# A change to a kernel

A Trainium2 kernel in raw Bass. Each change is traced through the code before it is run; then its result is given, and at the end why.

## The inputs

From the reference program:

~~~python
D_MODEL = 1024
BATCH = 1
SEQ = 256
DEPTH = 2
CHUNK = 64
WINDOW = 128
WINDOW_CHUNKS = WINDOW // CHUNK
EPS = 1e-6
NEG_INF = -1e30
N_Q_HEADS = 8
N_KV_HEADS = 2
HEAD_DIM = 64
ATTN_WIDTH = N_Q_HEADS * HEAD_DIM
KV_WIDTH = N_KV_HEADS * HEAD_DIM
GLA_HEADS = 4
GLA_WIDTH = D_MODEL - ATTN_WIDTH
GLA_HEAD_V = GLA_WIDTH // GLA_HEADS
GLA_KEY_WIDTH = GLA_WIDTH // 2
GLA_HEAD_K = GLA_KEY_WIDTH // GLA_HEADS
GATE_RANK = 16
GATE_TAU = 16.0
D_FF = 2816
IN_COLS = ATTN_WIDTH + 2 * KV_WIDTH + 2 * GLA_KEY_WIDTH + GLA_WIDTH + GATE_RANK + GLA_WIDTH
kernel_name = "hymba_swa_sink_gla_macaron"
_drawn_inputs = setup_inputs
def setup_inputs(seed: int = 0) -> dict:
    key = jax.random.key(seed)
    ks = jax.random.split(key, 24)
    nrm = lambda k, shape, scale: jax.random.normal(k, shape, jnp.float32) * scale
    gain = lambda k, shape: 1.0 + 0.02 * jax.random.normal(k, shape, jnp.float32)
    L, D, F = DEPTH, D_MODEL, D_FF
    return {
        "x": jax.random.normal(ks[0], (BATCH, SEQ, D), jnp.float32),
        "ffn1_norm": gain(ks[1], (L, D)),
        "ffn1_w_gate": nrm(ks[2], (L, D, F), D ** -0.5),
        "ffn1_w_up": nrm(ks[3], (L, D, F), D ** -0.5),
        "ffn1_w_down": nrm(ks[4], (L, F, D), F ** -0.5),
        "mix_norm": gain(ks[5], (L, D)),
        "w_in": nrm(ks[6], (L, D, IN_COLS), D ** -0.5),
        "attn_sinks": nrm(ks[7], (L, N_Q_HEADS), 0.5),
        "attn_out_norm": gain(ks[8], (L, ATTN_WIDTH)),
        "gla_gate_up": nrm(ks[9], (L, GATE_RANK, GLA_KEY_WIDTH), GATE_RANK ** -0.5),
        "gla_gate_bias": nrm(ks[10], (L, GLA_KEY_WIDTH), 0.1),
        "gla_out_norm": gain(ks[11], (L, GLA_HEAD_V)),
        "w_out": nrm(ks[12], (L, D, D), D ** -0.5),
        "ffn2_norm": gain(ks[13], (L, D)),
        "ffn2_w_gate": nrm(ks[14], (L, D, F), D ** -0.5),
        "ffn2_w_up": nrm(ks[15], (L, D, F), D ** -0.5),
        "ffn2_w_down": nrm(ks[16], (L, F, D), F ** -0.5),
        "final_norm": gain(ks[17], (D,)),
    }
def setup_inputs(seed=0):
    import zlib
    import numpy as np
    out = dict(_drawn_inputs(seed))
    spreads = {}
    factors = {'ffn1_norm': 3.634,
     'attn_out_norm': 13.384,
     'gla_gate_bias': 2.728,
     'gla_out_norm': 20.429,
     'ffn2_norm': 6.114,
     'final_norm': 8.248,
     'attn_sinks': 4.845}
    for name, (base, spread) in spreads.items():
        noise = np.random.default_rng([zlib.crc32(name.encode()), seed]).standard_normal(out[name].shape)
        drawn = base * np.exp(spread * noise) if base else spread * noise
        out[name] = __import__('jax').numpy.asarray(drawn.astype(out[name].dtype))
    for name, factor in factors.items():
        out[name] = (out[name] * factor).astype(out[name].dtype)
    return out
~~~

## The kernel

This version passes the check below. Parts that the changes do not touch are left out, as marked.

~~~python
from contextlib import ExitStack
import concourse.bass as bass
from concourse import mybir
F32 = mybir.dt.float32
F32R = mybir.dt.float32r
I32 = mybir.dt.int32
ALU = mybir.AluOpType
ACT = mybir.ActivationFunctionType
AX = mybir.AxisListType
P = 128
SEQ = 256
D = 1024
DEPTH = 2
KT = D // P
TT = SEQ // P
FF = 2816
UC = 256
GROUPS = FF // UC
FT = UC // P
CHUNK = 64
NCH = SEQ // CHUNK
HEADS = 8
HD = 64
GH = 4
DK = 64
RANK = 16
TAU = 16.0
EPS = 1e-6
SLOT = KT * UC
WIDE = UC + RANK
C_Q, C_K = 0, 512
C_QG, C_KG, C_VG, C_RG = 768, 1024, 1280, 1808
G_MIX, G_FFN2, G_NEXT = 0, KT, 2 * KT
G_ATT = 3 * KT
G_BIAS = G_ATT + 4
G_GLA = G_BIAS + 2
G_SINK = G_GLA + 1
G_UP = G_SINK + HEADS
NPAR = G_UP + 256
SEEN = 320
K_DIST, K_MASK, K_ID = 0, SEEN, SEEN + P
NCST = K_ID + P
FU = 3 * GROUPS
MU = 15
LU = 2 * FU + MU
FFN_TURN = (0, (FU + MU) // 3)
MIX_TURN = FU // 3
TURNS = LU // 3
FIRST = [(0,), (1,), (2, 3), (4, 5), (6, 7)]
LAST = len(FIRST) - 1
QUEUED = 2
WO_K = [(0,), (1,), (2, 3), (4,), (5,), (6, 7)]
WIDTH = [SLOT, KT * WIDE] + [SLOT] * 7 + [D * len(ks) for ks in WO_K]
(M_KV, M_V1, M_Q0, M_Q1, M_QG, M_KG, M_V0, M_R0, M_R1, M_WO) = range(10)
PAIRED = [M_Q0, M_Q1, M_WO, M_WO + 1, M_WO + 2]
STEP = 32
STACK = 3 * STEP
BLOCKS = ((1, 64, 192), (0, 256, 128))
ST = 1
WARM = 11
SETS = 6
KEEP = 10
ENDS = [(0, 2), (2, 4), (4, 5), (5, 6), (6, 8)]
RS = 8
MAGIC = float(0x5F3759DF)
def head(s):
    return s // 2 + 4 * (s % 2)
def trunk(nc, xt, par_d, gain0_d, cst_d, fg, fu, fd, w_in, w_out, out):
    ctx = ExitStack()
    with ctx:
        def sb(name, shape, dt=F32):
            return ctx.enter_context(nc.sbuf_tensor(name, shape, dt))
        def sem(name):
            return ctx.enter_context(nc.semaphore(name))
# ... lines 75 to 123 left out
        S = sb("S", [P, HEADS, 3 * P])
        PT = sb("PT", [P, HEADS, 3 * P])
# ... lines 126 to 128 left out
        L = sb("L", [P, HEADS, 2])
# ... lines 130 to 132 left out
        AT = sb("AT", [P, 8, P])
# ... lines 134 to 139 left out
        def o_tile(tt, h):
            return ps[1 + h % 2][:, tt * UC + h // 2 * P:tt * UC + (h // 2 + 1) * P]
# ... lines 142 to 144 left out
        ps = [ctx.enter_context(nc.psum_tensor(f"ps{i}", [P, 512], F32)) for i in range(8)]
        acc = [ps[4 + i][:, :].rearrange("p (m t) -> p m t", m=2) for i in range(4)]
        def tiles(bank):
            return ps[bank][:, :].rearrange("p (m t) -> p m t", m=2)
        def split_views(slot, width, halves):
            r, h, lo = raw[:, slot, 0:width], whi[:, slot, 0:width], wlo[:, slot, 0:width]
            if halves:
                r = r.rearrange("p (h n c) -> p h n c", h=2, c=HD)
                h, lo = (w.rearrange("p (n h c) -> p h n c", h=2, c=HD) for w in (h, lo))
            return r, h, lo
        ident = cst[:, K_ID:K_ID + P]
        dist = cst[:, K_DIST:K_DIST + SEEN]
        mask = cst[:, K_MASK:K_MASK + P].bitcast(I32)
# ... lines 158 to 186 left out
        ss_done = sem("ss_done")
        rs_step = sem("rs_step")
# ... lines 189 to 195 left out
        s_up, up_step = sem("up_loaded"), sem("up_step")
        vt_ps, va_ev, logit_ps = sem("vt_ps"), sem("va_ev"), sem("logit_ps")
        z_ev, gate_act, lg_done, la_done, b_done, bd_done = (
            sem(n) for n in ("z_ev", "gate_act", "lg_done", "la_done", "b_done", "bd_done"))
        eb_done, enb_done, eend_done = sem("eb_done"), sem("enb_done"), sem("eend_done")
        qg_ev, qe_done, kg_ev, ke_done, kend_done = (
            sem(n) for n in ("qg_ev", "qe_done", "kg_ev", "ke_done", "kend_done"))
        sc_ps, S_ev, max_done, soft_step, nm_done, ds_done = (
            sem(n) for n in ("sc_ps", "S_ev", "max_done", "soft_step", "nm_done", "ds_done"))
        exp_done, es_done, inv_step, pn_done = (
            sem(n) for n in ("exp_done", "es_done", "inv_step", "pn_done"))
        ket_ps, ket_ev, pt_ps, pt_ev, pv_ps, at_ev = (
            sem(n) for n in ("ket_ps", "ket_ev", "pt_ps", "pt_ev", "pv_ps", "at_ev"))
        v_ev, A_ps, A_ev, upd_ps, st_done = (sem(n) for n in ("v_ev", "A_ps", "A_ev", "upd_ps", "st_done"))
        sg_done, o_ps, og_done, og_ps = (sem(n) for n in ("sg_done", "o_ps", "og_done", "og_ps"))
        asq_done, asum_done, ass_done, rA_ps = (
            sem(n) for n in ("asq_done", "asum_done", "ass_done", "rA_ps"))
        osq_done = sem("osq_done")
        am_done, mhi_done, mlo_done = sem("am_done"), sem("mhi_done"), sem("mlo_done")
        scaled_done = sem("scaled_done")
        s_fin = [sem(f"fin{p}") for p in range(len(ENDS))]
        s_out = sem("stored")
        block = ctx.enter_context(nc.Block())
        def first_piece(q, u, ks, signal):
            w, c = ((fg[0], 0), (fu[0], 0), (fg[0], UC), (fu[0], UC))[u]
            q.dma_start(raw[:, u % 3, ks[0] * UC:(ks[-1] + 1) * UC].rearrange("p (k c) -> p k c", k=len(ks)),
                        w[0, ks[0] * P:(ks[-1] + 1) * P, c:c + UC].rearrange("(k p) c -> p k c", p=P)
                        ).then_inc(signal, 16)
        @block.sync
        def _(sp):
            def load(slot, turn, src, width, shape):
                sp.wait_ge(lo_done, 3 * turn + slot - 2)
                sp.sem_inc(waits_met, 1)
                dst = raw[:, slot, 0:width]
                if shape:
                    dst = dst.rearrange(*shape[0], **shape[1])
                sp.dma_start(dst, src).then_inc(loaded[slot], 16)
            by_k = (("p (k c) -> p k c",), dict(k=KT))
            by_f = (("p (k c) -> p k c",), dict(k=FT))
            def up_unit(w, l, g):
                return w[bass.ds(l, 1), :, bass.ds(g * UC, UC)].rearrange("a (k p) c -> p (a k) c", p=P)
            def down_unit(w, l, g):
                return w[bass.ds(l, 1), bass.ds(g * UC, UC), :].rearrange("a (k p) c -> p (a k) c", p=P)
            def group0(f, l, turn):
                load(0, turn, up_unit(fg[f], l, 0), SLOT, by_k)
                load(1, turn, up_unit(fu[f], l, 0), SLOT, by_k)
            def group(f, l, g, turn):
                load(2, turn + g - 1, up_unit(fg[f], l, g), SLOT, by_k)
                load(0, turn + g, up_unit(fu[f], l, g), SLOT, by_k)
                load(1, turn + g, down_unit(fd[f], l, g - 1), SLOT, by_f)
            sp.dma_start(gain0[:, :], gain0_d).then_inc(s_gain0, 16)
            for p, ks in enumerate(FIRST):
                sp.dma_start(resid[:, ks[0]:ks[-1] + 1, :], xt[:, ks[0]:ks[-1] + 1, :]).then_inc(s_x[p], 16)
                for u in range(3):
                    if u or p >= QUEUED:
                        first_piece(sp, u, ks, s_piece[u][p])
            sp.dma_start(cst[:, :], cst_d).then_inc(s_cst, 16)
            for p in range(KT // 2):
                if p + 1 < LAST:
                    sp.wait_ge(lo_piece, 3 * (p + 1) + 1)
                else:
                    sp.wait_ge(lo_done, 1)
                sp.sem_inc(waits_met, 1)
                first_piece(sp, 3, (2 * p, 2 * p + 1), s_fourth[p])
            for l in range(DEPTH):
                t0 = l * TURNS
                if l:
                    load(0, t0 + 1, up_unit(fu[0], l, 1), SLOT, by_k)
                load(1, t0 + 1, down_unit(fd[0], l, 0), SLOT, by_f)
                sp.wait_ge(xlo_done, KT * (3 * l + 1))
                sp.sem_inc(waits_met, 1)
                sp.dma_start(par[:, :], par_d[bass.ds(l, 1), :, :].rearrange("a p n -> p (a n)")).then_inc(s_par, 16)
                if l:
                    sp.wait_ge(up_step, 2 * l)
                else:
                    sp.wait_ge(s_set, SETS)
                sp.sem_inc(waits_met, 1)
                for n in range(3):
                    sp.dma_start(up32[n * STEP:n * STEP + RANK, :], par_d[bass.ds(l, 1), 0:RANK, G_UP:G_UP + 256].rearrange(
                        "a p n -> p (a n)")).then_inc(s_up, 16)
                with sp.Fori(2, GROUPS) as g:
                    group(0, l, g, t0)
                load(2, t0 + GROUPS - 1, down_unit(fd[0], l, GROUPS - 1), SLOT, by_f)
                tm = t0 + MIX_TURN
                wi = w_in[bass.ds(l, 1), :, :].rearrange("a (k p) c -> p (a k) c", p=P)
                cols = {M_KV: C_K, M_V1: C_VG + UC, M_QG: C_QG, M_KG: C_KG, M_V0: C_VG,
                        M_R0: C_RG, M_R1: C_RG + UC}
                for i in range(MU):
                    if i in cols:
                        n = WIDTH[i] // KT
                        src, shape = wi[:, :, cols[i]:cols[i] + n], by_k
                    elif i in PAIRED:
                        if i in (M_Q0, M_Q1):
                            c = C_Q + (i - M_Q0) * P
                            dst = raw[:, i % 3, 0:SLOT].rearrange("p (h k c) -> p h k c", h=2, k=KT)
                            halves = [(dst[:, h], wi[:, :, c + h * 4 * HD:c + h * 4 * HD + P]) for h in range(2)]
                        else:
                            ks = WO_K[i - M_WO]
                            wo = w_out[bass.ds(l, 1), 0:512, :].rearrange("a (h j p) c -> h p (a j) c", h=2, p=HD)
                            halves = [(raw[HD * h:HD * h + HD, i % 3, 0:WIDTH[i]].rearrange(
                                "p (k c) -> p k c", k=len(ks)), wo[h, :, ks[0]:ks[-1] + 1, :]) for h in range(2)]
                        sp.wait_ge(lo_done, 3 * (tm + i // 3) + i % 3 - 2)
                        sp.sem_inc(waits_met, 1)
                        sp.dma_start(*halves[0]).then_inc(half_loaded[i % 3], 16)
                        sp.dma_start(*halves[1]).then_inc(loaded[i % 3], 16)
                        continue
                    else:
                        ks = WO_K[i - M_WO]
                        shape = (("p (k c) -> p k c",), dict(k=len(ks)))
                        src = w_out[bass.ds(l, 1), ks[0] * P:(ks[-1] + 1) * P, :].rearrange(
                            "a (k p) c -> p (a k) c", p=P)
                    load(i % 3, tm + i // 3, src, WIDTH[i], shape)
                t1 = t0 + FFN_TURN[1]
                group0(1, l, t1)
                with sp.Fori(1, GROUPS) as g:
                    group(1, l, g, t1)
                load(2, t1 + GROUPS - 1, down_unit(fd[1], l, GROUPS - 1), SLOT, by_f)
                if l < DEPTH - 1:
                    group0(0, l + 1, t0 + TURNS)
                    load(2, t0 + TURNS, up_unit(fg[0], l + 1, 1), SLOT, by_k)
            for n in (0, 1, 3):
                a, b = ENDS[n]
                sp.wait_ge(s_fin[n], 1)
                sp.dma_start(out[:, a:b, :], sq[:, a:b, :]).then_inc(s_out, 16)
            sp.wait_ge(s_out, 16 * len(ENDS))
        @block.tensor
        def _(pe):
            def three(o, w_hi, w_lo, x_hi, x_lo, start, stop):
                pe.matmul(o, w_hi, x_hi, start=start, stop=False, skip_group_check=True)
                pe.matmul(o, w_hi, x_lo, start=False, stop=False, skip_group_check=True)
                return pe.matmul(o, w_lo, x_hi, start=False, stop=stop, skip_group_check=True)
            def split_ready(slot, turn):
                pe.wait_ge(lo_done, 3 * turn + slot + 1)
            def weights(slot, k, per, a, n):
                return (whi[:, slot, k * per + a:k * per + a + n], wlo[:, slot, k * per + a:k * per + a + n])
            def sum_of(m, alone):
                return tiles(2)[:, 0, :] if alone and m == KT - 1 else acc[m // 2][:, m % 2, :]
            def up_tile(o, slot, ft):
                for k in range(KT):
                    w_hi, w_lo = weights(slot, k, UC, ft * P, P)
                    last = three(o, w_hi, w_lo, xhi[:, k, :], xlo[:, k, :], k == 0, k == KT - 1)
                return last
            def up(slot, turn, bank):
                split_ready(slot, turn)
                for ft in range(FT):
                    last = up_tile(tiles(bank)[:, ft, :], slot, ft)
                last.then_inc(unit_done, 1)
            def down(slot, turn, hb, first, alone=False, halves=False):
                if halves:
                    pe.wait_ge(half_split, 1)
                else:
                    split_ready(slot, turn)
                for ft in range(FT):
                    if halves and ft:
                        split_ready(slot, turn)
                    for m in range(KT):
                        w_hi, w_lo = weights(slot, ft, D, m * P, P)
                        last = three(sum_of(m, alone), w_hi, w_lo, hhi[hb][:, ft, :], hlo[hb][:, ft, :],
                                     first and ft == 0 and (m % 2 == 0 or (alone and m == KT - 1)), False)
                last.then_inc(unit_done, 1)
            def finish(slot, turn, per_k, x_hi, x_lo):
                split_ready(slot, turn)
                for m in range(KT):
                    for n, (h, lo) in enumerate(zip(x_hi, x_lo)):
                        w_hi, w_lo = weights(slot, n, per_k, m * P, P)
                        last = three(sum_of(m, False), w_hi, w_lo, h, lo, False, n == len(x_hi) - 1)
                    if m == KT - 1:
                        last.then_inc(unit_done, 1)
                    elif m % 2:
                        last.then_inc(acc_pair, 1)
            def finish_two(turn, grp):
                def add(m, slot, ft, stop=False):
                    w_hi, w_lo = weights(slot, ft, D, m * P, P)
                    return three(sum_of(m, True), w_hi, w_lo, hhi[slot - 1][:, ft, :], hlo[slot - 1][:, ft, :], False, stop)
                split_ready(1, turn)
                for m in range(KT):
                    add(m, 1, 0)
                for ms in ((0, 1), (2, 3), (4, 5), (6,), (7,)):
                    for m in ms:
                        last = add(m, 1, 1)
                    if ms[0] == 0:
                        pe.wait_ge(hlo_done, grp + GROUPS)
                        split_ready(2, turn)
                    elif ms[0] == KT - 1:
                        last.then_inc(unit_done, 1)
                    for m in ms:
                        add(m, 2, 0)
                        last = add(m, 2, 1, stop=True)
                    last.then_inc(unit_done if ms[0] == KT - 1 else acc_pair, 1)
            def square_sums(v):
                pe.wait_ge(sqsum_done, v + 1)
                for t in range(TT):
                    last = pe.matmul(ps[3][:, t:t + 1], sqsum[:, t * P:(t + 1) * P], ones[:, 0:1],
                                     start=True, stop=True, skip_group_check=True)
                last.then_inc(ss_done, 1)
            def spread(o, call, y, n):
                pe.wait_ge(rs_step, RS * (call + 1))
                for i in range(n):
                    last = pe.transpose(o[i // 4][:, i % 4 * P:(i % 4 + 1) * P], y[:, i:i + 1].to_broadcast([P, P]), ident)
                return last
            def half_rows(bank, a=0):
                pe.transpose(ps[bank][:, a:a + HD], ident[0:HD, :], ident[0:HD, 0:HD])
            def spread_r(call, y):
                spread([ps[3][:, 256:512]], call, y, TT).then_inc(rb_ps, 1)
            def up_pairs(bank, slot, v):
                for p in range(KT // 2):
                    for ft in range(FT):
                        for k in (2 * p, 2 * p + 1):
                            if ft == 0:
                                pe.wait_ge(xlo_done, KT * v + k + 1)
                            w_hi, w_lo = weights(slot, k, UC, ft * P, P)
                            last = three(tiles(bank)[:, ft, :], w_hi, w_lo, xhi[:, k, :], xlo[:, k, :],
                                         k == 0 and ft == 0, k == KT - 1)
                last.then_inc(unit_done, 1)
            def piece_hi(u, p, bank):
                if p < LAST:
                    pe.wait_ge(hi_piece, 3 * p + u + 1)
                else:
                    pe.wait_ge(hi_done, u + 1)
                for k in FIRST[p]:
                    for ft in range(FT):
                        pe.matmul(tiles(bank)[:, ft, :], weights(u, k, UC, ft * P, P)[0], xhi[:, k, :],
                                  start=k == 0 and ft == 0, stop=False, skip_group_check=True)
            def piece_lo(u, p, bank):
                for k in FIRST[p]:
                    pe.wait_ge(xlo_done, k + 1)
                    for ft in range(FT):
                        pe.matmul(tiles(bank)[:, ft, :], weights(u, k, UC, ft * P, P)[0], xlo[:, k, :],
                                  start=False, stop=False, skip_group_check=True)
                if p < LAST:
                    pe.wait_ge(lo_piece, 3 * p + u + 1)
                else:
                    split_ready(u, 0)
                for k in FIRST[p]:
                    for ft in range(FT):
                        last = pe.matmul(tiles(bank)[:, ft, :], weights(u, k, UC, ft * P, P)[1], xhi[:, k, :],
                                         start=False, stop=k == KT - 1, skip_group_check=True)
                if p == LAST:
                    last.then_inc(unit_done, 1)
                elif u == 0:
                    last.then_inc(first_free, 1)
            def first_units():
                for p in range(len(FIRST)):
                    piece_hi(0, p, 2)
                    if p < 2:
                        piece_hi(1, p, 7)
                    piece_lo(0, p, 2)
                    if p == LAST:
                        square_sums(0)
                    if p >= 2:
                        piece_hi(1, p, 7)
                    piece_hi(2, p, 0)
                    piece_lo(1, p, 7)
                    if p == LAST:
                        pe.wait_ge(s_cst, 16)
                        spread_r(0, rs_y)
                        half_rows(5)
                    piece_lo(2, p, 0)
                for p in range(KT // 2):
                    if p < KT // 2 - 1:
                        pe.wait_ge(lo_piece, 3 * LAST + p + 1)
                    else:
                        split_ready(0, 1)
                    for ft in range(FT):
                        for k in (2 * p, 2 * p + 1):
                            w_hi, w_lo = weights(0, k, UC, ft * P, P)
                            last = three(tiles(1)[:, ft, :], w_hi, w_lo, xhi[:, k, :], xlo[:, k, :],
                                         k == 0 and ft == 0, k == KT - 1)
                last.then_inc(unit_done, 1)
            def begin_ffn(v, t):
                split_ready(0, t)
                up_pairs(2, 0, v)
                split_ready(1, t)
                pe.wait_ge(resid_up, 4 * (v + 1))
                up_tile(tiles(7)[:, 0, :], 1, 0)
                square_sums(v)
                up_tile(tiles(7)[:, 1, :], 1, 1).then_inc(unit_done, 1)
            def ffn(f, l):
                t = l * TURNS + FFN_TURN[f]
                v = 3 * l + 2 * f
                grp = (2 * l + f) * GROUPS
                if l == 0 and f == 0:
                    first_units()
                else:
                    split_ready(2, t)
                    up_tile(tiles(0)[:, 0, :], 2, 0)
                    spread_r(5 * l + 4 * f, rs_y)
                    half_rows(1)
                    up_tile(tiles(0)[:, 1, :], 2, 1).then_inc(unit_done, 1)
                    up(0, t + 1, 1)
                pe.wait_ge(hlo_done, grp + 1)
                if f:
                    pe.wait_ge(resid_up, 4 * (3 * l + 3))
                else:
                    pe.wait_ge(resid_up, 4 * (3 * l + 1))
                alone = f == 1 and l == DEPTH - 1
                down(1, t + 1, 0, True, alone, l == 0 and f == 0)
                with pe.Fori(2, GROUPS - alone) as g:
                    pe.wait_ge(a_done, grp + g)
                    up(2, t + g - 1, 0)
                    pe.wait_ge(u_done, grp + g)
                    up(0, t + g, 1)
                    pe.wait_ge(hlo_done, grp + g)
                    down(1, t + g, 0, False, alone)
                if alone:
                    g = GROUPS - 1
                    pe.wait_ge(a_done, grp + g)
                    up(2, t + g - 1, 0)
                    pe.wait_ge(u_done, grp + g)
                    up(0, t + g, 1)
                    pe.wait_ge(hlo_done, grp + g)
                    finish_two(t + g, grp)
                    return
                pe.wait_ge(hlo_done, grp + GROUPS)
                finish(2, t + GROUPS - 1, D, [hhi[1][:, i, :] for i in range(FT)],
                       [hlo[1][:, i, :] for i in range(FT)])
            def project(i, t, o, between=None):
                slot, turn = i % 3, t + i // 3
                split_ready(slot, turn)
                for ft in range(FT):
                    last = up_tile(o[:, ft, :], slot, ft)
                    if ft == 0 and between:
                        between()
                last.then_inc(unit_done, 1)
            def project_tokens(i, t, outs, between=None):
                slot, turn = i % 3, t + i // 3
                split_ready(slot, turn)
                per = WIDTH[i] // KT
                for tt in range(TT):
                    for k in range(KT):
                        w_hi, w_lo = weights(slot, k, per, 0, per)
                        x = slice(tt * P, (tt + 1) * P)
                        last = three(outs[tt], xhi[:, k, x], xlo[:, k, x], w_hi, w_lo, k == 0, k == KT - 1)
                    if tt == 0 and between:
                        between()
                last.then_inc(unit_done, 1)
            def scores(s, l):
                j, b, bank = s // 2, HD * (s % 2), 4 + s % 4
                if s >= 4:
                    pe.wait_ge(S_ev, HEADS * l + s - 3)
                for t, a, n in BLOCKS:
                    last_key = (t + 1) * P
                    last = pe.matmul(ps[bank][:, a:a + n], qT[b:b + HD, j, t * P:(t + 1) * P],
                                     kv[b:b + HD, 0, last_key - n:last_key],
                                     start=True, stop=True, skip_group_check=True)
                last.then_inc(sc_ps, 1)
            def turn_probs(s, l):
                bank = 5 + s % 3
                pe.wait_ge(pn_done, HEADS * l + s + 1)
                if s < 3:
                    pe.wait_ge(S_ev, HEADS * (l + 1))
                else:
                    pe.wait_ge(pt_ev, HEADS * l + s - 2)
                for b in range(3):
                    last = pe.transpose(ps[bank][:, b * P:(b + 1) * P], S[:, s, b * P:(b + 1) * P], ident)
                last.then_inc(pt_ps, 1)
            def mix(l):
                t = l * TURNS + MIX_TURN
                v = 3 * l + 1
                ev = l + 1
                split_ready(0, t)
                up_pairs(0, 0, v)
                project_tokens(M_V1, t, [ps[1][:, 0:WIDE], ps[2][:, 0:WIDE]], lambda: square_sums(v))
                pe.wait_ge(resid_up, 4 * (v + 1))
                spread_r(5 * l + 1, rcol)
                def rank_tokens():
                    pe.wait_ge(rb_done, v + 1)
                    pe.wait_ge(lr_hi, 2 * ev)
                    pe.wait_ge(lr_lo, ev)
                    for tt in range(TT):
                        last = pe.transpose(ps[3][0:STACK, tt * P:(tt + 1) * P], lr_tok[:, tt, :], ident)
                    last.then_inc(lr_ps, 1)
                project(M_Q0, t, tiles(7), rank_tokens)
                pe.wait_ge(kv_ev, ev)
                pe.wait_ge(lr_ev, ev)
                for tt in range(TT):
                    last = pe.transpose(ps[3][:, tt * P:(tt + 1) * P], kv[:, 1, tt * P:(tt + 1) * P], ident)
                last.then_inc(vt_ps, 1)
                pe.wait_ge(up_step, 2 * ev)
                for j in range(2):
                    last = pe.matmul(tiles(4)[:, j, :], up_w[:, j * P:(j + 1) * P], glr[:, :],
                                     start=True, stop=True, skip_group_check=True)
                last.then_inc(logit_ps, 1)
                project(M_Q1, t, tiles(0))
                pe.wait_ge(q_ev, 2 * l + 1)
                pe.wait_ge(z_ev, 2 * ev)
                for s in range(4):
                    scores(s, l)
                pe.wait_ge(v_ev, 4 * l + 2)
                project(M_QG, t, tiles(1))
                pe.wait_ge(q_ev, 2 * l + 2)
                for s in range(4, HEADS):
                    scores(s, l)
                project(M_KG, t, tiles(2))
                project_tokens(M_V0, t, [ps[0][:, 0:UC], ps[0][:, UC:2 * UC]])
                pe.wait_ge(va_ev, ev)
                pe.wait_ge(S_ev, HEADS * ev)
                pe.wait_ge(ke_done, ev)
                pe.wait_ge(qe_done, ev)
                for j in range(2):
                    for tt in range(TT):
                        for h in (2 * j, 2 * j + 1):
                            b, c = DK * (h % 2), (2 * j + tt) * P
                            last = pe.matmul(ps[3 + h % 2][:, c:c + P], ke[b:b + DK, j, tt * P:(tt + 1) * P],
                                             qe[b:b + DK, j, tt * P:(tt + 1) * P],
                                             start=True, stop=True, skip_group_check=True)
                            if j == 1 and tt == TT - 1:
                                last.then_inc(A_ps, 1)
                pe.wait_ge(qg_ev, ev)
                pe.wait_ge(kend_done, ev)
                for j in range(2):
                    for tt in range(TT):
                        last = pe.transpose(ps[1][:, (2 * j + tt) * P:(2 * j + tt + 1) * P],
                                            kend[:, j, tt * P:(tt + 1) * P], ident)
                last.then_inc(ket_ps, 1)
                for s in range(HEADS):
                    turn_probs(s, l)
                for j in range(4):
                    bank = (7, 5)[j // 2]
                    pe.wait_ge(pt_ev, HEADS * l + max(2 * j + 2, (6, 7)[j // 2]))
                    for s in (2 * j, 2 * j + 1):
                        b = HD * (s % 2)
                        o = tiles(bank)[b:b + HD, j % 2, :]
                        pe.matmul(o[:, 0:P], va[:, 0, b:b + HD], PT[:, s, 2 * P:3 * P],
                                  start=True, stop=True, skip_group_check=True)
                        pe.matmul(o[:, P:2 * P], va[:, 0, b:b + HD], PT[:, s, 0:P],
                                  start=True, stop=False, skip_group_check=True)
                        last = pe.matmul(o[:, P:2 * P], va[:, 1, b:b + HD], PT[:, s, P:2 * P],
                                         start=False, stop=True, skip_group_check=True)
                    if j % 2:
                        last.then_inc(pv_ps, 1)
                pe.wait_ge(ket_ev, ev)
                pe.wait_ge(v_ev, 4 * ev)
                pe.wait_ge(pt_ev, HEADS * ev)
                pe.sem_inc(waits_met, 1)
                for c in range(3):
                    if c == 1:
                        pe.wait_ge(A_ev, 2 * ev)
                        pe.sem_inc(waits_met, 1)
                    for h in range(GH):
                        j, b, r = h // 2, DK * (h % 2), CHUNK * (c % 2)
                        o = ps[(6, 4, 6)[c]][b:b + DK, (c // 2 * 2 + j) * P:(c // 2 * 2 + j + 1) * P]
                        last = pe.matmul(o, ket[r:r + CHUNK, 2 * j + c // 2, b:b + DK],
                                         vg[r:r + CHUNK, c // 2, h * P:(h + 1) * P],
                                         start=True, stop=True, skip_group_check=True)
                last.then_inc(upd_ps, 1)
                def attention_sums():
                    pe.wait_ge(asum_done, ev)
                    for tt in range(TT):
                        last = pe.matmul(ps[3][:, tt:tt + 1], sqsum_a[:, tt * P:(tt + 1) * P], ones[:, 0:1],
                                         start=True, stop=True, skip_group_check=True)
                    last.then_inc(ass_done, 1)
                project_tokens(M_R0, t, [ps[0][:, 0:UC], ps[0][:, UC:2 * UC]], attention_sums)
                pe.wait_ge(kg_ev, ev)
                for tt in range(TT):
                    for h in range(GH):
                        pe.matmul(o_tile(tt, h), AT[:, 4 * (h % 2) + 2 * (h // 2) + tt, :], vg[:, tt, h * P:(h + 1) * P],
                                  start=tt == 0 and h < 2, stop=False, skip_group_check=True)
                spread([ps[3][:, 256:512]], 5 * l + 2, rs_y, TT).then_inc(rA_ps, 1)
                pe.wait_ge(st_done, 5 * ev)
                for c in range(1, NCH):
                    for h in range(GH):
                        j, b, r = h // 2, DK * (h % 2), CHUNK * (c % 2)
                        last = pe.matmul(o_tile(c // 2, h)[r:r + CHUNK, :], qe[b:b + DK, j, c * CHUNK:(c + 1) * CHUNK],
                                         Sta[b:b + DK, c - 1, j, :], start=False, stop=True, skip_group_check=True)
                        if c == NCH - 1 and h >= 2:
                            last.then_inc(o_ps, 1)
                pe.wait_ge(sg_done, 4 * l + 2)
                project_tokens(M_R1, t, [ps[0][:, 0:UC], ps[0][:, UC:2 * UC]])
                pe.wait_ge(at_ev, 2 * ev)
                for i in range(M_WO, MU - 1):
                    slot, turn = i % 3, t + i // 3
                    split_ready(slot, turn)
                    ks = WO_K[i - M_WO]
                    if ks[0] < 4:
                        pe.wait_ge(mlo_done, 4 * l + 1 + ks[0] // 2)
                    else:
                        pe.wait_ge(mlo_done, 4 * l + 3)
                    for n, k in enumerate(ks):
                        for m in range(KT):
                            w_hi, w_lo = weights(slot, n, D, m * P, P)
                            last = three(acc[m // 2][:, m % 2, :], w_hi, w_lo, mixhi[k], mixlo[k],
                                         k == 0 and m % 2 == 0, False)
                    last.then_inc(unit_done, 1)
                    if i == M_WO + 1:
                        pe.wait_ge(og_done, 2 * ev)
                        for h in range(GH):
                            for tt in range(TT):
                                last = pe.transpose(ps[3 * (h // 2)][:, (h % 2 * TT + tt) * P:(h % 2 * TT + tt + 1) * P],
                                                    o_tok[:, tt, h * P:(h + 1) * P], ident)
                            if h % 2:
                                last.then_inc(og_ps, 1)
                        half_rows(1)
                pe.wait_ge(mlo_done, 4 * ev)
                i, ks = MU - 1, WO_K[-1]
# ... lines 691 to 703 left out
            def column_sums(squares, first=False, last=False):
                for t in range(TT):
                    done = pe.matmul(ps[3][:, t:t + 1], squares[:, t * P:(t + 1) * P], ones[:, 0:1],
                                     start=first and t == 0, stop=last, skip_group_check=True)
                return done
            def tile_sums(m, **flags):
                pe.wait_ge(sq_done, 2 * (3 * DEPTH - 1) + m - 2)
                return column_sums(sq[:, m, :], **flags)
# ... lines 712 to 715 left out
            for _ in range(KEEP):
                pe.transpose(ps[1][:, 0:P], ident, ident)
            spread_r(5 * DEPTH, rs_y)
            spread([ps[0]], 5 * DEPTH, rs_y, TT).then_inc(rb_ps, 1)
        @block.scalar
        def _(act):
            def split_hi(slot, turn, width=SLOT, halves=False):
                act.wait_ge(loaded[slot], 16 * (turn if slot else turn - 1))
                act.wait_ge(unit_done, ST + 3 * turn + slot - 2)
                r, h, _ = split_views(slot, width, halves)
                nc.scalar.activation(h, r, ACT.Copy).then_inc(hi_done, 1)
            def first_hi(u, p):
                act.wait_ge(s_piece[u][p], 16)
                c = slice(FIRST[p][0] * UC, (FIRST[p][-1] + 1) * UC)
                nc.scalar.activation(whi[:, u, c], raw[:, u, c], ACT.Copy
                                     ).then_inc(hi_piece if p < LAST else hi_done, 1)
            def fourth_hi(p):
                act.wait_ge(s_fourth[p], 16)
                if p + 1 < LAST:
                    act.wait_ge(first_free, p + 2)
                else:
                    act.wait_ge(unit_done, ST + 1)
                c = slice(2 * p * UC, (2 * p + 2) * UC)
                nc.scalar.activation(whi[:, 0, c], raw[:, 0, c], ACT.Copy
                                     ).then_inc(hi_piece if p < KT // 2 - 1 else hi_done, 1)
            def half_hi(ft):
                act.wait_ge(loaded[1], 16)
                act.wait_ge(unit_done, ST + 2)
                c = slice(ft * D, (ft + 1) * D)
                nc.scalar.activation(whi[:, 1, c], raw[:, 1, c], ACT.Copy).then_inc(hi_done if ft else half_up, 1)
            def gains(v, gain):
                for p in range(KT // 2):
                    act.wait_ge(resid_up, 4 * v + p + 1)
                    for m in (2 * p, 2 * p + 1):
                        nc.scalar.activation(xhi[:, m, :], resid[:, m, :], ACT.Copy,
                                             scale=gain[:, m:m + 1]).then_inc(xhi_done, 1)
            def squares():
                for half in range(2):
                    four = slice(4 * half, 4 * half + 4)
                    nc.scalar.activation(sq[:, four, :], resid[:, four, :], ACT.Square).then_inc(sq_done, 1)
            def silu(n):
                act.wait_ge(a_done, n + 1)
                nc.scalar.activation(s32[:, :, :], a32[:, :, :], ACT.Silu).then_inc(silu_done, 1)
            def h_hi(hb, n, turn=None):
                act.wait_ge(h_done, n + 1)
                if turn is not None:
                    act.wait_ge(unit_done, ST + 3 * turn + 2)
                nc.scalar.activation(hhi[hb][:, :, :], h32[:, :, :], ACT.Copy).then_inc(hhi_done, 1)
            def ffn(f, l, after):
                t = l * TURNS + FFN_TURN[f]
                grp = (2 * l + f) * GROUPS
                if l or f:
                    split_hi(0, t + 1)
                    split_hi(1, t + 1)
                    silu(grp)
                    h_hi(0, grp)
                else:
                    silu(0)
                    half_hi(0)
                    h_hi(0, 0)
                    half_hi(1)
                with act.Fori(1, GROUPS - 1) as g:
                    split_hi(2, t + g)
                    silu(grp + g)
                    split_hi(0, t + g + 1)
                    h_hi(0, grp + g, t + g)
                    split_hi(1, t + g + 1)
                g = GROUPS - 1
                split_hi(2, t + g)
                silu(grp + g)
                h_hi(1, grp + g)
                after()
# ... lines 788 to 790 left out
                def split_mix(i):
                    if i in PAIRED:
                        in_slot = [u for u in PAIRED if u % 3 == i % 3]
                        act.wait_ge(half_loaded[i % 3], 16 * (len(in_slot) * l + in_slot.index(i) + 1))
                    split_hi(i % 3, t + i // 3, WIDTH[i], halves=i in (M_Q0, M_Q1))
                def v_out(i, outs):
                    act.wait_ge(unit_done, ST + 3 * t + i + 1)
                    h = UC * (i == M_V1)
                    for tt in range(TT):
                        nc.scalar.activation(vg[:, tt, h:h + UC], outs[tt], ACT.Copy, scale=rcol[:, tt:tt + 1]
                                             ).then_inc(v_ev, 1)
# ... lines 802 to 831 left out
                def exps(half):
                    act.wait_ge(nm_done, 2 * l + half + 1)
                    for s in range(4 * half, 4 * half + 4):
                        for tt, a, n in BLOCKS:
                            e = nc.scalar.activation(S[:, s, a:a + n], S[:, s, a:a + n], ACT.Exp,
                                                     bias=nm[:, s, tt:tt + 1], accum_out=L[:, s, tt:tt + 1])
                        e.then_inc(exp_done, 1)
                    act.wait_ge(ds_done, 2 * l + half + 1)
                    nc.scalar.activation(es[:, 4 * half:4 * half + 4, :], ds[:, 4 * half:4 * half + 4, :],
                                         ACT.Exp).then_inc(es_done, 1)
                def probs_out(s):
                    act.wait_ge(pt_ps, HEADS * l + s + 1)
                    nc.scalar.copy(PT[:, s, :], ps[5 + s % 3][:, 0:3 * P]).then_inc(pt_ev, 1)
# ... lines 845 to 861 left out
                def gate_out(i):
                    act.wait_ge(unit_done, ST + 3 * t + i + 1)
                    c = UC * (i == M_R1)
                    for tt in range(TT):
                        nc.scalar.activation(sg_tok[:, tt, c:c + UC], ps[0][:, tt * UC:(tt + 1) * UC], ACT.Silu,
                                             scale=rcol[:, tt:tt + 1]).then_inc(sg_done, 1)
# ... lines 868 to 907 left out
                def to_mixer():
                    split_hi(0, t0 + MIX_TURN, WIDTH[0])
                    split_hi(1, t0 + MIX_TURN, WIDTH[1])
                    act.wait_ge(s_par, 16 * (l + 1))
                    gains(3 * l + 1, par[:, G_MIX:G_MIX + KT])
# ... lines 913 to 920 left out
                def to_next():
                    if l < DEPTH - 1:
                        split_hi(0, t0 + TURNS)
                        split_hi(1, t0 + TURNS)
                        gains(3 * l + 3, par[:, G_NEXT:G_NEXT + KT])
                        split_hi(2, t0 + TURNS)
                        squares()
                ffn(1, l, to_next)
            v = 3 * DEPTH
            def scaled(m):
                nc.scalar.activation(work[:, m, :], resid[:, m, :], ACT.Copy,
                                     scale=par[:, G_NEXT + m:G_NEXT + m + 1]).then_inc(scaled_done, 1)
# ... lines 933 to 945 left out
        def _(dve):
            def split_lo(slot, turn, width=SLOT, halves=False):
                dve.wait_ge(hi_done, 3 * turn + slot + 1)
                r, h, lo = split_views(slot, width, halves)
                nc.vector.tensor_tensor(lo, r, h.bitcast(F32), ALU.subtract).then_inc(lo_done, 1)
            def gain_lo(v, m, gain):
                dve.wait_ge(xhi_done, KT * v + m + 1)
                nc.vector.scalar_tensor_tensor(out=xlo[:, m, :], in0=resid[:, m, :], scalar=gain[:, m:m + 1],
                                               in1=xhi[:, m, :].bitcast(F32), op0=ALU.mult, op1=ALU.subtract
                                               ).then_inc(xlo_done, 1)
            def first_lo(u, p):
                if p < LAST:
                    dve.wait_ge(hi_piece, 3 * p + u + 1)
                else:
                    dve.wait_ge(hi_done, u + 1)
                c = slice(FIRST[p][0] * UC, (FIRST[p][-1] + 1) * UC)
                nc.vector.tensor_tensor(wlo[:, u, c], raw[:, u, c], whi[:, u, c].bitcast(F32), ALU.subtract
                                        ).then_inc(lo_piece if p < LAST else lo_done, 1)
            def fourth_lo(p):
                if p < KT // 2 - 1:
                    dve.wait_ge(hi_piece, 3 * LAST + p + 1)
                else:
                    dve.wait_ge(hi_done, 4)
                c = slice(2 * p * UC, (2 * p + 2) * UC)
                nc.vector.tensor_tensor(wlo[:, 0, c], raw[:, 0, c], whi[:, 0, c].bitcast(F32), ALU.subtract
                                        ).then_inc(lo_piece if p < KT // 2 - 1 else lo_done, 1)
            def half_lo(ft):
                if ft:
                    dve.wait_ge(hi_done, 5)
                else:
                    dve.wait_ge(half_up, 1)
                c = slice(ft * D, (ft + 1) * D)
                nc.vector.tensor_tensor(wlo[:, 1, c], raw[:, 1, c], whi[:, 1, c].bitcast(F32), ALU.subtract
                                        ).then_inc(lo_done if ft else half_split, 1)
# ... lines 980 to 996 left out
                def then(k, ins):
                    ins.then_inc(rs_step, 1)
                    if k < RS:
                        dve.wait_ge(rs_step, base + k)
# ... lines 1001 to 1013 left out
            def add_eps(o, x, y, count):
                return nc.vector.scalar_tensor_tensor(out=o, in0=x, scalar=EPS * count / P, in1=y,
                                                      op0=ALU.add, op1=ALU.add)
            def norm_r(v, call, y):
                dve.wait_ge(ss_done, v + 1)
                rsqrt(call, ps[3][:, 0:TT], TT, D, y[:, 0:TT])
            def flat(a, b):
                return sq[:, a:b, :].rearrange("p m t -> p (m t)")
            def sum_squares(v, steps):
                dve.wait_ge(sq_done, 2 * v)
                nc.vector.tensor_tensor(flat(0, 4), flat(0, 4), flat(4, 8), ALU.add).then_inc(sum_step, 1)
                dve.wait_ge(sum_step, steps + 1)
                nc.vector.tensor_tensor(flat(0, 2), flat(0, 2), flat(2, 4), ALU.add).then_inc(sum_step, 1)
                dve.wait_ge(sum_step, steps + 2)
                add_eps(sqsum[:, :], sq[:, 0, :], sq[:, 1, :], D).then_inc(sqsum_done, 1)
            def norm_b(v):
                dve.wait_ge(rb_ps, v + 1)
                nc.vector.tensor_copy(rB[:, :], ps[3][:, 256:512]).then_inc(rb_done, 1)
            def r_tiles(n):
                return rB[:, :].unsqueeze(1).to_broadcast([P, n, SEQ])
            def gate_out(n, unit, bank=0):
                dve.wait_ge(unit_done, ST + unit + 1)
                nc.vector.tensor_tensor(a32[:, :, :], tiles(bank), r_tiles(2), ALU.mult).then_inc(a_done, 1)
            def up_out(n, unit, bank=1):
                dve.wait_ge(unit_done, ST + unit + 1)
                nc.vector.tensor_tensor(u32[:, :, :], tiles(bank), r_tiles(2), ALU.mult).then_inc(u_done, 1)
                dve.wait_ge(u_done, n + 1)
                dve.wait_ge(silu_done, n + 1)
                nc.vector.tensor_tensor(h32[:, :, :], s32[:, :, :], u32[:, :, :], ALU.mult).then_inc(h_done, 1)
            def h_lo(hb, n):
                dve.wait_ge(hhi_done, n + 1)
                nc.vector.tensor_tensor(hlo[hb][:, :, :], h32[:, :, :], hhi[hb][:, :, :].bitcast(F32),
                                        ALU.subtract).then_inc(hlo_done, 1)
            def stacked_weights(l):
                dve.wait_ge(s_up, 48 * (l + 1))
                if l:
                    dve.wait_ge(logit_ps, l)
                nc.vector.tensor_copy(up_w[:, :], up32[:, :]).then_inc(up_step, 1)
                dve.wait_ge(up_step, 2 * l + 1)
                low = slice(2 * STEP, STACK)
                nc.vector.tensor_tensor(up_w[low, :], up32[low, :], up_w[low, :].bitcast(F32),
                                        ALU.subtract).then_inc(up_step, 1)
            def ffn(f, l, v, after):
                t = l * TURNS + FFN_TURN[f]
                grp = (2 * l + f) * GROUPS
                if l or f:
                    norm_r(v, 5 * l + 4 * f, rs_y)
                    split_lo(0, t + 1)
                    norm_b(v)
                    dve.wait_ge(rb_done, v + 1)
                    gate_out(grp, 3 * t, 2)
                    up_out(grp, 3 * t + 1, 7)
                    split_lo(1, t + 1)
                    h_lo(0, grp)
                else:
                    fourth_lo(0)
                    norm_r(0, 0, rs_y)
                    fourth_lo(1)
                    norm_b(0)
                    dve.wait_ge(rb_done, 1)
                    gate_out(0, 0, 2)
                    fourth_lo(2)
                    up_out(0, 1, 7)
                    fourth_lo(3)
                    h_lo(0, 0)
                    half_lo(0)
                    half_lo(1)
                with dve.Fori(1, GROUPS - 1) as g:
                    split_lo(2, t + g)
                    gate_out(grp + g, 3 * (t + g) - 1)
                    split_lo(0, t + g + 1)
                    up_out(grp + g, 3 * (t + g))
                    h_lo(0, grp + g)
                    split_lo(1, t + g + 1)
                g = GROUPS - 1
                split_lo(2, t + g)
                gate_out(grp + g, 3 * (t + g) - 1)
                up_out(grp + g, 3 * (t + g))
                h_lo(1, grp + g)
                if f == 0:
                    stacked_weights(l)
                after()
            def mix(l):
# ... lines 1097 to 1099 left out
                def split_mix(i):
                    split_lo(i % 3, t + i // 3, WIDTH[i], halves=i in (M_Q0, M_Q1))
                def done(i):
                    dve.wait_ge(unit_done, ST + 3 * t + i + 1)
# ... lines 1104 to 1119 left out
                nc.vector.tensor_copy(glr[:, :], ps[3][0:STACK, 0:SEQ]).then_inc(lr_ev, 1)
                def q_out(half, bank):
                    nc.vector.scalar_tensor_tensor(out=qT[:, 2 * half:2 * half + 2, :], in0=tiles(bank),
                                                   scalar=HD ** -0.5, in1=r_tiles(2), op0=ALU.mult, op1=ALU.mult
                                                   ).then_inc(q_ev, 1)
                done(M_Q0)
# ... lines 1126 to 1129 left out
                def biased(s):
                    dve.wait_ge(sc_ps, HEADS * l + s + 1)
                    nc.vector.scalar_tensor_tensor(out=S[:, s, 64:384], in0=dist, scalar=2.0 ** -(head(s) + 1),
                                                   in1=ps[4 + s % 4][:, 64:384], op0=ALU.mult, op1=ALU.add
                                                   ).then_inc(S_ev, 1)
# ... lines 1135 to 1290 left out
                def to_mixer():
                    split_lo(0, t0 + MIX_TURN, WIDTH[0])
                    dve.wait_ge(s_par, 16 * (l + 1))
                    residual(3 * l + 1, 3 * (t0 + MIX_TURN) - 1, 0.5, par[:, G_MIX:G_MIX + KT])
                    split_lo(1, t0 + MIX_TURN, WIDTH[1])
                def to_next():
                    if l < DEPTH - 1:
                        split_lo(0, t0 + TURNS)
                        residual(3 * l + 3, 3 * (t0 + TURNS) - 1, 0.5, par[:, G_NEXT:G_NEXT + KT])
                        split_lo(1, t0 + TURNS)
                        sum_squares(3 * l + 3, 7 * l + 8)
                        split_lo(2, t0 + TURNS)
# ... lines 1303 to 1310 left out
            v = 3 * DEPTH
            def last_residual(a, b, bank):
                x = resid[:, a:b, :]
                nc.vector.scalar_tensor_tensor(out=x, in0=tiles(bank)[:, 0:b - a, :], scalar=0.5, in1=x,
                                               op0=ALU.mult, op1=ALU.add).then_inc(resid_up, 1)
            for p in range(3):
# ... lines 1317 to 1337 left out
            def add(o, a, b):
                return nc.gpsimd.tensor_tensor(o, a, b, ALU.add)
            def flat(a, b):
                return sq[:, a:b, :].rearrange("p m t -> p (m t)")
# ... lines 1342 to 1352 left out
def _layouts(a):
    import numpy as np
    def tiles(g):
        return np.ascontiguousarray(g.reshape(-1, P).T)
    x = np.ascontiguousarray(a["x"][0].T.reshape(KT, P, SEQ).transpose(1, 0, 2))
    par = np.zeros((DEPTH, P, NPAR), np.float32)
    for l in range(DEPTH):
        par[l, :, G_MIX:G_MIX + KT] = tiles(a["mix_norm"][l])
        par[l, :, G_FFN2:G_FFN2 + KT] = tiles(a["ffn2_norm"][l])
        par[l, :, G_NEXT:G_NEXT + KT] = tiles(a["ffn1_norm"][l + 1] if l + 1 < DEPTH else a["final_norm"])
        att = a["attn_out_norm"][l].reshape(2, 4, HD)
        par[l, :, G_ATT:G_ATT + 4] = att.transpose(0, 2, 1).reshape(P, 4)
        par[l, :, G_BIAS:G_BIAS + 2] = tiles(a["gla_gate_bias"][l])
# ... lines 1366 to 1382 left out
def kernel(**inputs):
# ... lines 1384 to 1393 left out
    ap = {n: nc.dram_tensor(f"in_{n}", v.shape, F32, kind="ExternalInput").ap() for n, v in arrays.items()}
    out = nc.dram_tensor("out_x", (P, KT, SEQ), F32, kind="ExternalOutput").ap()
# ... lines 1396 to 1401 left out
~~~

## The check

Each version is built for the chip and then run in the instruction-level simulator with its race detector on. The run must end, and the outputs must be finite and agree with the reference within bounds. A version can fail by a data race, a semaphore race, a deadlock, NaN or inf, wrong values, a read of memory that it has not written, or a refusal by the build. The simulator fills memory that was never written with NaN and refuses most reads of bytes that still belong to an earlier tile. The race detector takes semaphore waits and drains, with what follows from them, as order. Queue order serves between TensorE's matmuls and transposes, except in the row-tile case below; on another engine it does not order a compute instruction's write after an earlier compute instruction's read, whatever the distance. It also counts as data races, when nothing orders them, two engines on one PSUM bank and 32-partition quadrant, reads included; two matmuls from different row tiles of one tiling mode into one bank and quadrant; and two Pool instructions in which different Q7 cores both read or both write the same 16 partitions, the cores being counted from each operand's start partition. A wait on an engine's compute instruction covers its earlier compute instructions. Most reads of SBUF or PSUM bytes last written under another tensor's name are refused, padding included.

## Change 1, to the kernel above

~~~diff
--- before.py
+++ after.py
@@ -469,6 +469,7 @@
                 pe.wait_ge(resid_up, 4 * (v + 1))
                 up_tile(tiles(7)[:, 0, :], 1, 0)
                 square_sums(v)
+                half_rows(3, 256)
                 up_tile(tiles(7)[:, 1, :], 1, 1).then_inc(unit_done, 1)
             def ffn(f, l):
                 t = l * TURNS + FFN_TURN[f]
@@ -480,7 +481,6 @@
                     split_ready(2, t)
                     up_tile(tiles(0)[:, 0, :], 2, 0)
                     spread_r(5 * l + 4 * f, rs_y)
-                    half_rows(1)
                     up_tile(tiles(0)[:, 1, :], 2, 1).then_inc(unit_done, 1)
                     up(0, t + 1, 1)
                 pe.wait_ge(hlo_done, grp + 1)
~~~

### Trace

1. Hunk by hunk.
   - Hunk 1, in `begin_ffn`: adds `half_rows(3, 256)` between `square_sums(v)` and the second `up_tile` into bank 7. It writes `ps[3][:, 256:320]` and reads `ident[0:HD, :]` and `ident[0:HD, 0:HD]`. It has no wait and no increment.
   - Hunk 2, in `ffn`, the `else` branch: removes `half_rows(1)`, which wrote `ps[1][:, 0:64]`. It also had no wait and no increment.

2. Legality of the new instruction. `half_rows` is `pe.transpose(ps[bank][:, a:a + HD], ident[0:HD, :], ident[0:HD, 0:HD])`. The input is 64 partitions by 128, and the output is 128 partitions by 64 fp32 columns. Columns 256 to 319 lie inside the 512 of bank 3, and the output is in PSUM. Both operands start at partition 0, as in the existing calls. `ident` is part of `cst`; PE waited `s_cst` at 16 in `first_units`, long before any `begin_ffn`. The operands are sound.

3. The removed block. Does anything depend on `half_rows(1)`? After it, `up(0, t + 1, 1)` starts both tiles of bank 1 with `k == 0` as start, so the 64 columns were overwritten anyway. No wait leaves with it. The removal costs no order and no data.

4. When does the added line run? `ffn` for `l or f` starts PE at `split_ready(2, t)`, while DVE takes unit 0 from bank 2 and unit 1 from bank 7 (`gate_out(grp, 3 * t, 2)`, `up_out(grp, 3 * t + 1, 7)`). Those are exactly the units `begin_ffn` makes, so it must run before each later FFN. Its calls are in lines left out. Take l = 1, f = 0: v = 3, t = 30 (FU = 33, MU = 15, LU = 81, TURNS = 27, so t is in fact 27; corrected in step 5).

5. With t = 27 and v = 3, PE runs `up_pairs(2, 0, 3)`, `up_tile(tiles(7)[:, 0, :], 1, 0)`, then `square_sums(3)`. That waits `sqsum_done` at 4, writes `ps[3][:, 0:1]` and `ps[3][:, 1:2]`, and its last matmul does `last.then_inc(ss_done, 1)`, making 4. The new transpose is next in the queue and writes bank 3, all 128 partitions, hence all four quadrants.

6. Who reads bank 3 then? DVE: `norm_r(v, call, y)` does `dve.wait_ge(ss_done, v + 1)`, which is 4, and calls `rsqrt(call, ps[3][:, 0:TT], ...)`. The body of `rsqrt` is partly left out, but `ps[3][:, 0:2]` is its input, so the read falls after that wait. Columns 0:2 and 256:320 do not overlap. Does that save it? No: the Trainium skill's PSUM page makes a TensorE write and a VectorE read of one bank and quadrant a collision even with disjoint columns.

7. Is the transpose ordered before the read? The wait on `ss_done` covers the square-sum matmuls and what precedes them, not the later transpose. The next PE increment after it is `up_tile(tiles(7)[:, 1, :], 1, 1).then_inc(unit_done, 1)`, to ST + 3*27 + 2 = 84. On DVE, `to_next` ends with `sum_squares`, then `split_lo(2, t0 + TURNS)`, which waits on `hi_done`. ACT's `split_hi(2, 27)` waits `unit_done` at ST + 81 = 82, met before the new transpose. `norm_r` then comes first in DVE's `ffn`; the first DVE wait on unit_done 84 is in `up_out(grp, 3 * t + 1, 7)`, after the read.

8. Is the read ordered before the transpose? PE would have to wait for DVE. `square_sums` waits only `sqsum_done`, which precedes the read. The wait that closes this for ordinary writers of columns 256:512 is in `spread`: `pe.wait_ge(rs_step, RS * (call + 1))`, after the rsqrt steps. It sits in `ffn`, later than the new line, which skips it.

9. Other readers. `norm_b` copies `ps[3][:, 256:512]` only after `rb_ps`, which follows `spread_r`; that rewrites columns 256:511 later in PE order, so values stay right. Columns 0:2 keep their data, since a transpose clears only written-bits elsewhere in the bank. No value fault, and no wait count changes, so neither deadlock nor a semaphore race arises.

10. Weighing. The one fault is the unordered PE write against DVE's read of bank 3, in every `begin_ffn`. Neither direction has a covering wait, so it holds on every schedule and does not depend on timing margins. The forecast is a data race, a PSUM bank conflict on `ps[3]`.

Verdict before the run: it fails with a data race (chance of passing: 4 in 100).

### Result

The version failed with a data race.

~~~text
PsumBankConflict: PSUM bank conflict (core 0): DVE READ(ps3) and the earlier PE WRITE(ps3) both use PSUM bank 3, partitions 0-31, and nothing orders them: the earlier instruction is PE instruction #2430 and engine DVE is only synchronized with PE instructions through #2429.
Prior Instruction I-1884 :  PE Matmult out=[dt.float32@ps3_set+256:[[512, 128], [1, 64]]] in=[dt.float32@cst_set+448:[[576, 64], [1, 64]], dt.float32@cst_set+448:[[576, 64], [1, 128]]] start_tensor_calc=True stop_tensor_calc=True is_transpose=True tile_size=(64, 128) tile_position=(0, 0) 
Current Instruction I-5442 : DVE TensorScalarPtr wait:S[ss_done]>=3 out=[dt.int32@rs_y_set:[[8, 128], [1, 2]]] in=[dt.int32@ps3_set:[[512, 128], [1, 2]], -0.5, 1597463007] op0=AluOpType.mult reverse0=False op1=AluOpType.add reverse1=False apply_transpose=False is_tensor_scalar_addr=False is_scalar_tensor_tensor=False is_tensor_tensor_scan=False negate_second_output=False  update:S[rs_step]++1
~~~

## Trying a fix

Steps 6 to 8 found this fault. The DVE read waiting on ss_done>=3 is norm_r for v = 2; PE #2430, writing ps3+256, is half_rows(3, 256), one past the covered #2429. The transpose belongs after the sqsum_done wait but before the matmuls that raise ss_done.

~~~diff
--- before.py
+++ after.py
@@ -469,6 +469,7 @@
                 pe.wait_ge(resid_up, 4 * (v + 1))
                 up_tile(tiles(7)[:, 0, :], 1, 0)
+                pe.wait_ge(sqsum_done, v + 1)
+                half_rows(3, 256)
                 square_sums(v)
-                half_rows(3, 256)
                 up_tile(tiles(7)[:, 1, :], 1, 1).then_inc(unit_done, 1)
             def ffn(f, l):
~~~

The ss_done increment now follows the transpose in PE order, so the wait in norm_r covers it. The sqsum_done wait gives the transpose the same protection from earlier bank 3 readers as the square sums, which touch the same quadrants. The repeated wait has the same threshold and adds no count. The sums start after the transpose and overwrite their columns. What remains is an old user of columns 256:320 in left-out lines, which seems unlikely. Chance of passing: 93 in 100.

The patched version passed the check.

The run confirms that the transpose ahead of the square sums is covered by `ss_done`; the patched version was not run on a chip. This cures the fault: the write itself is now ordered on both sides. The added `sqsum_done` wait stands before the transpose and orders it after DVE's earlier reads of bank 3; the wait inside `square_sums`, which comes only after the transpose, could not do that and now repeats the threshold. That all earlier readers lie behind `sqsum_done` rests partly on left-out lines. It gives up the place behind the sums, which now start after the transpose. The forecast's "seems unlikely" rested on left-out lines; the run showed no such conflict.

## Why change 1 failed

A wait on an engine's compute instruction covers that instruction and the engine's earlier compute instructions, not a later one. Two engines on one PSUM bank and quadrant need an order even with disjoint columns; the check's rules say so. Before the change the transpose wrote bank 1, away from this read.

A chip is exposed too: the Trainium skill's PSUM page measures a TensorE write against a VectorE read there as a collision with wrong data.

The trace in hindsight. The trace's forecast was right. Step 7 decided it, and step 8 closed the other direction.

Step 4's "t = 30" is false: TURNS is 81 // 3 = 27, as step 5 corrects. Steps 5 to 7 trace v = 3; the reported pair is the earlier v = 2, where `FFN_TURN` gives t = 16.

Step 9's "Columns 0:2 keep their data" is true: outside its own output the transpose clears only written-bits, those of columns 0:2 included, and no data. Step 9's "No value fault" fails on a chip, where a colliding read mostly returns wrong data.

Step 6 rested on the left-out `rsqrt`, step 4 on unseen calls of `begin_ffn`; the message settles both for v = 2.

To carry over. When a PE instruction is placed behind the one that signals a reader, check its PSUM bank and quadrants against that reader: the semaphore does not cover the new write, and disjoint columns do not separate the two engines.
